# A change to a kernel

A Trainium2 kernel in raw Bass. Each change is traced through the code before it is run; then its result is given, and at the end why.

## The inputs

From the reference program:

~~~python
D_MODEL = 1024
BATCH = 1
SEQ = 2048
DEPTH = 2
CHUNK = 64
N_META = 16
Q_BLOCK = 128
N_MIXERS = 2
MLA_HEADS = 16
QK_NOPE = 64
QK_ROPE = 32
V_HEAD = 64
Q_LORA = 384
KV_LORA = 256
MLA_WIDTH = MLA_HEADS * V_HEAD
MLA_IN = Q_LORA + KV_LORA + QK_ROPE + MLA_WIDTH
ROPE_BASE = 10000.0
CONV_WIDTH = D_MODEL
CONV_K = 3
CONV_IN = 4 * CONV_WIDTH
DN_ALPHA = (2 * DEPTH) ** 0.25
DN_BETA = (8 * DEPTH) ** -0.25
N_MLA_LAYERS = (DEPTH + 1) // 2
N_CONV_LAYERS = DEPTH // 2
LN_EPS = 1e-5
RMS_EPS = 1e-6
NEG_INF = -1e30
kernel_name = 'chunked_mla_shortconv_deepnorm_trunk'
_drawn_inputs = setup_inputs
def setup_inputs(seed: int = 0) -> dict:
    key = jax.random.key(seed)
    ks = jax.random.split(key, 20)
    f32 = jnp.float32
    nrm = lambda k, shape, s: jax.random.normal(k, shape, f32) * s
    x = nrm(ks[0], (BATCH, SEQ, D_MODEL), 1.0)
    offset = jax.random.randint(ks[1], (BATCH, 1), 0, 8, dtype=jnp.int32) * CHUNK
    positions = (offset + jnp.arange(SEQ, dtype=jnp.int32)[None, :]).astype(jnp.int32)
    meta_tokens = nrm(ks[2], (N_META, D_MODEL), 1.0)
    ln_g = 1.0 + nrm(ks[3], (DEPTH, D_MODEL), 0.02)
    ln_b = nrm(ks[4], (DEPTH, D_MODEL), 0.02)
    mla_w_in = nrm(ks[5], (N_MLA_LAYERS, D_MODEL, MLA_IN), D_MODEL ** -0.5)
    mla_q_norm_g = 1.0 + nrm(ks[6], (N_MLA_LAYERS, Q_LORA), 0.02)
    mla_w_uq = nrm(ks[7], (N_MLA_LAYERS, Q_LORA, MLA_HEADS * (QK_NOPE + QK_ROPE)), Q_LORA ** -0.5)
    mla_kv_norm_g = 1.0 + nrm(ks[8], (N_MLA_LAYERS, KV_LORA), 0.02)
    mla_w_uk = nrm(ks[9], (N_MLA_LAYERS, KV_LORA, MLA_HEADS * QK_NOPE), KV_LORA ** -0.5)
    mla_w_uv = nrm(ks[10], (N_MLA_LAYERS, KV_LORA, MLA_HEADS * V_HEAD), KV_LORA ** -0.5 * DN_BETA)
    mla_w_o = nrm(ks[11], (N_MLA_LAYERS, MLA_WIDTH, D_MODEL), MLA_WIDTH ** -0.5 * DN_BETA)
    conv_w_in = nrm(ks[12], (N_CONV_LAYERS, D_MODEL, CONV_IN), D_MODEL ** -0.5)
    conv_w = nrm(ks[13], (N_CONV_LAYERS, CONV_K, CONV_WIDTH), CONV_K ** -0.5)
    conv_w_out = nrm(ks[14], (N_CONV_LAYERS, CONV_WIDTH, D_MODEL), CONV_WIDTH ** -0.5 * DN_BETA)
    return {'x': x, 'positions': positions, 'meta_tokens': meta_tokens,
            'ln_g': ln_g, 'ln_b': ln_b,
            'mla_w_in': mla_w_in, 'mla_q_norm_g': mla_q_norm_g, 'mla_w_uq': mla_w_uq,
            'mla_kv_norm_g': mla_kv_norm_g, 'mla_w_uk': mla_w_uk, 'mla_w_uv': mla_w_uv,
            'mla_w_o': mla_w_o,
            'conv_w_in': conv_w_in, 'conv_w': conv_w, 'conv_w_out': conv_w_out}
def setup_inputs(seed=0):
    import zlib
    import numpy as np
    out = dict(_drawn_inputs(seed))
    spreads = {}
    factors = {'meta_tokens': 8.0,
     'mla_w_in': 5.577,
     'mla_q_norm_g': 8.0,
     'mla_w_uq': 6.371,
     'mla_kv_norm_g': 8.0,
     'mla_w_uk': 6.791,
     'mla_w_uv': 5.574,
     'mla_w_o': 5.581}
    for name, (base, spread) in spreads.items():
        noise = np.random.default_rng([zlib.crc32(name.encode()), seed]).standard_normal(out[name].shape)
        drawn = base * np.exp(spread * noise) if base else spread * noise
        out[name] = __import__('jax').numpy.asarray(drawn.astype(out[name].dtype))
    for name, factor in factors.items():
        out[name] = (out[name] * factor).astype(out[name].dtype)
    return out
~~~

## The kernel

This version passes the check below. Parts that the changes do not touch are left out, as marked.

~~~python
import concourse.bass as bass
import numpy as np
from concourse import mybir
from collections import namedtuple
from contextlib import ExitStack
F32 = mybir.dt.float32
F32R = mybir.dt.float32r
I32 = mybir.dt.int32
ALU = mybir.AluOpType
ACT = mybir.ActivationFunctionType
AX = mybir.AxisListType.X
P = 128
D = 1024
KD = D // P
SEQ, META = 2048, 16
T = SEQ + META
PAD = P - META
TP = T + PAD
HEADS, NOPE, ROPE, VH = 16, 64, 32, 64
PAIRS = HEADS // 2
QL, KVL = 384, 256
KQ, KKV = QL // P, KVL // P
# ... lines 23 to 27 left out
HALF = 512
NT = SEQ // P
TURN = float(2 * np.pi)
TURN1 = 6.28125
TURN2 = float(np.float32(np.floor((TURN - TURN1) * 2**22) / 2**22))
TURN3 = TURN - TURN1 - TURN2
ROUND = 12582912.0
PI_BELOW = 3.1415925
# ... lines 36 to 38 left out
    return nc.tensor.matmul(out, w_lo, x_hi, start=False, stop=stop)
def round_hi(nc, out, x, zero):
    shape = list(x.shape)
    none = zero[:, 0:1] if len(shape) == 2 else zero[:, 0:1].rearrange("p (a b) -> p a b", b=1)
    return nc.gpsimd.tensor_tensor(out, x, none.to_broadcast(shape), ALU.add)
CA = 258
# ... lines 45 to 51 stand in the diff
def value_tiles(c):
    tiles = [(0, META)] + [(META + P * b, P) for b in range(SEQ // P)]
    return [(t0, n) for t0, n in tiles if c * CA < t0 + n <= c * CA + CA]
def outputs_of(kind, g):
    if kind == "z":
        return [("z", m, None, "ACT") for m in range(KD)]
    if g >= NCA:
# ... lines 59 to 62 left out
OUTS_OF = {(kind, g): [r for r, o in enumerate(OUTS) if o[:2] == (kind, g)] for kind, g in STEPS_P if kind != "p"}
TAKER = [o[5] for o in OUTS]
TAKEN = [TAKER[:r + 1].count(TAKER[r]) for r in range(len(OUTS))]
STAGE = 8
def stage_slots():
    slot, stores, after, at = [], [0] * STAGE, [], 0
    last, queries_stored = [None] * STAGE, []
    for o in OUTS:
        n = 2 if o[2] in "vr" else 1
        at = (at + n - 1) // n * n % STAGE
        used = range(at, at + n)
        after.append(sorted({last[s] for s in used if last[s] is not None}))
        for s in used:
            of = s if o[2] == "r" else at
# ... lines 77 to 81 left out
        at = (at + n) % STAGE
    return slot, after, [16 * n for n in stores], queries_stored
SLOT, SLOT_AFTER, STORED, QUERIES_STORED = stage_slots()
# ... lines 85 to 92 left out
    last, loads, free, value = [-1] * 4, [0] * 4, [], []
# ... lines 94 to 100 left out
PIECES_AT = {("p", 0): [("uk", 0), ("uk", 1)], ("o", 0): [("uv", 0), ("uv", 1)],
# ... lines 102 to 111 left out
def load_queries(sp, raw, h, queries, semaphore, parts=range(3)):
    qn_d, qc_d, qs_d = queries
    at = 32 * (h % 4)
    of = qn_d[h // 2, 64 * (h % 2):64 * (h % 2) + 64, :], qc_d[h // 4, at:at + 32, :], qs_d[h // 4, at:at + 32, :]
    for n in parts:
        sp.dma_start(raw[(0, 64, 96)[n]:(64, 96, P)[n], :], of[n]).then_inc(semaphore, 16)
def load_values(sp, raw_v, h, v_d, semaphore, parts=range(3)):
    cols = slice(h * VH, h * VH + VH)
    blocks = raw_v.rearrange("p (b d) -> p b d", d=VH)
    for n in parts:
        if n == 0:
            sp.dma_start(blocks[0:META, 0, :], v_d[0:META, cols]).then_inc(semaphore, 16)
        else:
            b = (n - 1) * (NT // 2)
            sp.dma_start(blocks[:, 1 + b:1 + b + NT // 2, :], v_d[META + P * b:META + P * b + T // 2 // P * P, cols].rearrange("(b p) c -> p b c", p=P)).then_inc(semaphore, 16)
def stage_p(nc, own, dram):
    x_a, w_x, w_uk, w_uv, w_uq, pos, rope_c, gains, ident_d, k_d, kr_d, v_d, queries, z_d = dram
    wx_hi, wx_lo, region, rot, stage = own.big_hi, own.big_lo, own.region, own.rot, own.stage
    work, small, w_raw = own.work, own.small, own.w_raw
    stored = own.stored
    with ExitStack() as ctx:
        sb = lambda n, s, d=F32: ctx.enter_context(nc.sbuf_tensor(n, s, d))
        sem = lambda n: ctx.enter_context(nc.semaphore(n))
        x_raw = own.x_raw.rearrange("p (k t) -> p k t", t=CA)
        x_hi, x_lo = sb("p_x_hi", [P, 2, KD, CA], F32R), sb("p_x_lo", [P, 2, KD, CA], F32R)
        means, g_sb, rc = own.means, own.gains, own.rope
# ... lines 138 to 149 stand in the diff
        consts_set, angle, sined = sem("p_consts_set"), sem("p_angle"), sem("p_sined")
# ... lines 151 to 157 stand in the diff
        LAST_P = 2 * NCA - 1
        tiles_of = lambda g: KKV if g < NCA else KQ
        copied_before = lambda g: KKV * min(g, NCA) + KQ * max(g - NCA, 0)
        latent_hi = lambda g: (region[:, LATENT:LATENT + KKV * T].rearrange("p (k t) -> p k t", t=T)[:, :, chunk_cols(g)] if g < NCA else
                               region[:, LATENT + g % 2 * KQ * CA:][:, 0:KQ * CA].rearrange("p (k t) -> p k t", t=CA))
        latent_lo = lambda g: (region[:, LATENT + KKV * T:LATENT + 2 * KKV * T].rearrange("p (k t) -> p k t", t=T)[:, :, chunk_cols(g)] if g < NCA else
                               region[:, LATENT + KKV * T + g % 2 * KQ * CA:][:, 0:KQ * CA].rearrange("p (k t) -> p k t", t=CA))
# ... lines 165 to 173 left out
                return region[:, UQ_AT[n] + lo * KQ * P:][:, 0:KQ * P]
            return region[:, ((2 * (name == "uv") + lo) * KKV + n) * D:][:, 0:D]
        def stage_of(r, rows=P):
            return stage[0:rows, SLOT[r] * CA:SLOT[r] * CA + (HALF if OUTS[r][2] == "v" else CA)]
        def bank_of(r, rows=P):
# ... lines 179 to 184 stand in the diff
            if g >= 2 and g - 2 <= LAST_P:
                eng.wait_ge(proj, 3 * (g - 2) + 3)
            elif g >= 2:
                eng.wait_ge(made, OUTS_OF["z", g - 2][-1] + 1)
        @block.sync
        def _(sp):
# ... lines 191 to 196 left out
            def load_x(g):
                sp.wait_ge(x_split, x_split_count(g - 1))
                sp.dma_start(x_raw[:, :, :], x_a[g % NCA]).then_inc(x_in, 16)
            def load_half_x0(n):
                sp.dma_start(x_raw[:, 4 * n:4 * n + 4, :], x_a[0, :, 4 * n:4 * n + 4, :]).then_inc(x0_in[n], 16)
            def store(r):
                kind, g, what, m, half, _ = OUTS[r]
                sp.wait_ge(taken[TAKER[r]], TAKEN[r])
                if what == "v":
                    t0, rows = value_tiles(g)[m]
                    to = v_d[t0:t0 + rows, half * HALF:half * HALF + HALF]
                else:
                    to = {"k": k_d, "q": queries[0], "r": queries[1], "z": z_d}[what][m, :, chunk_cols(g)]
# ... lines 210 to 223 stand in the diff
            load_piece(4)
            load_x(2)
            load_piece(5)
            load_piece(6)
# ... lines 228 to 238 stand in the diff
                        load_piece(next_piece)
                        next_piece += 1
                    continue
                if kind == "o" and g < LAST_P:
                    load_x(g + 3)
                if kind == "z" and g + 2 < 3 * NCA:
                    load_x(g + 2)
                if kind == "z" and g == KEYS_IN:
                    sp.wait_ge(kr_out, 16 * NCA)
                    for s in range(STAGE):
                        sp.wait_ge(stored[s], QUERIES_STORED[s])
                    sp.wait_ge(taken["DVE"], TAKEN[OUTS_OF["o", LAST_P][-1]])
                    sp.wait_ge(c_split, LAST_P + 1)
                    sp.dma_start(rot[64:96, :], kr_d).then_inc(first_in, 16)
                    for half in range(2):
                        sp.dma_start(rot[96 + 16 * half:112 + 16 * half, :], kr_d[16 - 16 * half:32 - 16 * half, :]).then_inc(first_in, 16)
                    sp.dma_start(rot[0:64, :], k_d[0, 0:64, :]).then_inc(first_in, 16)
                    load_values(sp, own.raw_v, 0, v_d, first_in)
                    sp.dma_start(own.ident[:, :], ident_d).then_inc(first_in, 16)
                if kind == "z" and g == QUERIES_IN:
                    sp.wait_ge(first_split, 2)
# ... lines 260 to 265 stand in the diff
                if g == LAST_P:
                    load_piece(next_piece)
                    next_piece += 1
            assert next_piece == len(PIECES), next_piece
        @block.gpsimd
        def _(pool):
            nc.gpsimd.memset(means[:, 0, :], 1.0 / KVL).then_inc(consts_set, 1)
            nc.gpsimd.memset(means[:, 1, :], 1.0 / QL).then_inc(consts_set, 1)
            steps = [0]
            def then(ins):
# ... lines 276 to 285 stand in the diff
                act.wait_ge(x_in, 16 * g)
                x_free(act, g)
                nc.scalar.activation(x_hi[:, g % 2], x_raw[:, :, :], ACT.Copy).then_inc(xh_done, 1)
            def split_weights(pieces):
                for name, n in pieces:
                    i = PIECE[name, n]
                    act.wait_ge(w_in[PIECES[i][2]], PIECE_IN[i])
                    if name == "uq":
                        act.wait_ge(made, OUTS_OF["o", NCA - 1][-1] + 1)
                    elif name == "x" and 8 <= n < 11:
                        act.wait_ge(proj, 3 * NCA)
                    elif name == "x" and n >= 11:
                        act.wait_ge(proj, 3 * (LAST_P + 1))
                    nc.scalar.activation(piece_to(i, 0), piece_raw(i), ACT.Copy).then_inc(w_hi_done, 1)
            def copies(g):
                for j in range(tiles_of(g)):
                    act.wait_ge(proj, 3 * g + j + 1)
# ... lines 303 to 312 stand in the diff
            def latent(g):
                act.wait_ge(normed, g + 1)
                nc.scalar.activation(latent_hi(g), craw[:, 0:tiles_of(g), :], ACT.Copy).then_inc(c_hi_done, 1)
# ... lines 316 to 323 stand in the diff
                act.wait_ge(x0_in[n], 16)
                nc.scalar.activation(x_hi[:, 0, 4 * n:4 * n + 4], x_raw[:, 4 * n:4 * n + 4, :], ACT.Copy).then_inc(xh_done, 1)
            def first_keys():
                act.wait_ge(first_in, FIRST_KEYS)
                act.wait_ge(made, OUTS_OF["o", LAST_P][-1] + 1)
                nc.scalar.activation(k_hi[:, 0, :], rot[:, :], ACT.Copy).then_inc(first_hi, 1)
                nc.scalar.activation(k_hi[64:P, 1, :], rot[64:P, :], ACT.Copy).then_inc(first_hi, 1)
            def first_queries():
                act.wait_ge(first_in, FIRST_KEYS + 48)
                nc.scalar.activation(q_hi[:, 0, :], rot[:, :], ACT.Copy).then_inc(first_hi, 1)
# ... lines 334 to 340 left out
            for kind, g in STEPS_P:
                if kind == "p":
                    if g == 0:
                        continue
                    if g == 1:
                        root(0)
                        split_x(2)
# ... lines 348 to 370 stand in the diff
                        take(r)
                    if kind == "o" and g < LAST_P:
                        root(g + 1)
                    for r in mine[1 if keys else 2:3 if keys else 4]:
                        take(r)
# ... lines 376 to 390 left out
        def _(pe):
            def bank_free(g, j):
                if g == 0:
                    return
                if g <= NCA and j == KKV:
                    pe.wait_ge(k_turned, 1 if g == 1 else g + 1)
# ... lines 397 to 406 left out
            def project(g, tiles=range(3)):
                if g:
                    pe.wait_ge(x_split, x_split_count(g))
                for j in tiles:
                    if g in (0, NCA):
                        pe.wait_ge(w_split, PIECE["x", j + 3 * (g >= NCA)] + 1)
# ... lines 413 to 472 left out
        def _(dve):
            steps = [0]
            def then(ins):
                steps[0] += 1
                ins.then_inc(dve_step, 1)
                dve.wait_ge(dve_step, steps[0])
            def split_x(g):
                dve.wait_ge(xh_done, x_hi_count(g))
                nc.vector.tensor_tensor(x_lo[:, g % 2], x_raw[:, :, :], x_hi[:, g % 2].bitcast(F32), ALU.subtract).then_inc(x_split, 1)
            def split_weights(pieces):
                for name, n in pieces:
                    i = PIECE[name, n]
                    dve.wait_ge(w_hi_done, i + 1)
                    nc.vector.tensor_tensor(piece_to(i, 1), piece_raw(i), piece_to(i, 0).bitcast(F32), ALU.subtract).then_inc(w_split, 1)
            def squares(g):
# ... lines 488 to 491 left out
                nc.vector.tensor_tensor(sq[:, 0:n, :], craw[:, 0:n, :], craw[:, 0:n, :], ALU.mult).then_inc(squared, 1)
            def keep_key():
                dve.wait_ge(proj, 3)
                dve.wait_ge(angle_step, 1)
                nc.vector.tensor_copy(kt, banks[:, 2, 0:CA]).then_inc(k_turned, 1)
# ... lines 497 to 514 stand in the diff
            def inverse(g):
                dve.wait_ge(rooted, g + 1)
                then(nc.vector.reciprocal(rt, rt))
            def newton(g):
                then(nc.vector.tensor_tensor(tmp, rt, rt, ALU.mult))
                then(nc.vector.tensor_tensor(tmp, tmp, ms, ALU.mult))
                then(nc.vector.tensor_scalar(tmp, tmp, -0.5, 1.5, ALU.mult, ALU.add))
                then(nc.vector.tensor_tensor(rt, rt, tmp, ALU.mult))
            def normalise(g):
                n, first = tiles_of(g), 0 if g < NCA else KKV
                for j in range(n):
                    last = nc.vector.scalar_tensor_tensor(craw[:, j, :], craw[:, j, :], g_sb[:, first + j:first + j + 1], rt, ALU.mult, ALU.mult)
                last.then_inc(normed, 1)
            def latent(g):
                dve.wait_ge(c_hi_done, g + 1)
# ... lines 530 to 537 stand in the diff
                            last = nc.vector.tensor_tensor(to[part:part + 64], bank_of(r)[part:part + 64], rot[table:table + 64, chunk_cols(OUTS[r][1])], ALU.mult)
                    last.then_inc(taken["DVE"], 1)
                else:
                    nc.vector.tensor_copy(stage_of(r), bank_of(r)).then_inc(taken["DVE"], 1)
            def split_half_x0(n):
                dve.wait_ge(xh_done, n + 1)
                part = slice(4 * n, 4 * n + 4)
                ins = nc.vector.tensor_tensor(x_lo[:, 0, part], x_raw[:, part, :], x_hi[:, 0, part].bitcast(F32), ALU.subtract)
                ins.then_inc(x_split, 1)
            def first_keys():
                dve.wait_ge(first_hi, 2)
                nc.vector.tensor_tensor(k_lo[:, 0, :], rot[:, :], k_hi[:, 0, :].bitcast(F32), ALU.subtract).then_inc(first_split, 1)
                nc.vector.tensor_tensor(k_lo[64:P, 1, :], rot[64:P, :], k_hi[64:P, 1, :].bitcast(F32), ALU.subtract).then_inc(first_split, 1)
            def first_queries():
                dve.wait_ge(first_hi, 3)
                nc.vector.tensor_tensor(q_lo[:, 0, :], rot[:, :], q_hi[:, 0, :].bitcast(F32), ALU.subtract).then_inc(first_split, 1)
# ... lines 554 to 562 left out
            for kind, g in STEPS_P:
                if kind == "p":
                    if g == 0:
                        continue
                    if g == 1:
                        mean_taken(0)
                        inverse(0)
                        newton(0)
                        normalise(0)
# ... lines 572 to 592 stand in the diff
                        then(nc.vector.tensor_scalar(rot[:, :], rot[:, :], SCALE, None, ALU.mult))
                    continue
                if kind == "z":
                    if g + 1 < 3 * NCA:
                        split_x(g + 1)
                    if g == KEYS_SPLIT:
# ... lines 599 to 602 left out
                mine = [r for r in OUTS_OF[kind, g] if TAKER[r] == "DVE"]
                chain = g < LAST_P
                extra = list(PIECES_AT.get((kind, g), ()))
                if g >= NCA:
# ... lines 607 to 613 left out
                    take(mine[1])
                    if chain:
                        newton(g + 1)
                        normalise(g + 1)
                    take(mine[2])
                    if chain:
                        latent(g + 1)
# ... lines 621 to 626 stand in the diff
                    take(r)
                if chain:
                    mean_taken(g + 1)
                for r in mine[first:first + 1]:
                    take(r)
                if chain:
                    inverse(g + 1)
# ... lines 634 to 651 left out
GROUND_P = 2 * P + KKV + KQ + 3
def own_memory(nc, ctx, outer, ident, ground, big_hi, big_lo):
    sb = lambda n, s, d=F32: ctx.enter_context(nc.sbuf_tensor(n, s, d))
    sem = lambda n: outer.enter_context(nc.semaphore(n))
# ... lines 656 to 658 left out
    rot, work, small, w_raw, x_raw, stage = (arena[:, sum(sizes[:n]):sum(sizes[:n + 1])] for n in range(6))
# ... lines 660 to 662 left out
    means, g_sb, rc = (ground[:, sum(sizes) + at:sum(sizes) + to] for at, to in ((0, 2 * P), (2 * P, 2 * P + KKV + KQ), (2 * P + KKV + KQ, GROUND_P)))
    return Own(region, big_hi, big_lo, rot, work, small, w_raw, x_raw, stage, means.rearrange("p (a c) -> p a c", c=P), g_sb, rc, ground[:, sum(sizes):], raw_v, o_b, o_t, p, ident,
               [sem(f"stored{i}") for i in range(STAGE)],
# ... lines 666 to 719 left out
    last = [letter for letter, late in zip(order, lagging) if late]
# ... lines 721 to 732 left out
def stage_b(nc, own, dram):
    k_d, v_d, queries, z_d, w_o, o_d, r_d, g_d = dram
    ident, wo_hi, wo_lo, raw, raw_v, p, o_b, o_t = own.ident, own.big_hi, own.big_lo, own.rot, own.raw_v, own.p, own.o_b, own.o_t
    stored = own.stored
    k_hi, k_lo, q_hi, q_lo = first_parts(own)
    raw_w = own.work[:, 0:D]
    with ExitStack() as ctx:
        sb = lambda n, s, d=F32: ctx.enter_context(nc.sbuf_tensor(n, s, d))
        sem = lambda n: ctx.enter_context(nc.semaphore(n))
# ... lines 742 to 766 left out
        half = lambda n: slice(64 * (n % 2), 64 * (n % 2) + 64)
# ... lines 768 to 774 left out
        def _(sp):
# ... lines 776 to 803 left out
            def sums(h):
                sp.wait_ge(r_done, h + 1)
                sp.dma_start(r_d[h:h + 1, META:T].rearrange("a (j p) -> p (a j)", p=P), r_sb[:, h % 2, 0:NT], allow_slow_non_contiguous=True).then_inc(r_out, 16)
                sp.dma_start(r_d[h:h + 1, 0:META].rearrange("a p -> p a"), r_sb[0:META, h % 2, NT:], allow_slow_non_contiguous=True).then_inc(r_out, 16)
            def last_sums():
                sp.wait_ge(r_copied, 1)
                sp.dma_start(r_d[HEADS - 1:HEADS, META:T].rearrange("a (j p) -> (a j) p", p=P), r_t[0:NT, :]).then_inc(r_out, 16)
# ... lines 811 to 818 left out
            def meta_sums():
                sp.wait_ge(r_out, 32 * HEADS)
                for e in range(2):
                    sp.dma_start(own.meta[64 * e:64 * e + 64, META_SUMS], r_d[HEADS - 2 + e:HEADS - 1 + e, 0:META].to_broadcast([64, META])).then_inc(own.meta_in, 16)
            def ungated(m):
                pair = m // 4
                if m == 0:
                    for s in range(STAGE):
                        sp.wait_ge(stored[s], STORED[s])
# ... lines 828 to 836 left out
                for e in range(2):
                    sp.dma_start(raw_gate[64 * e:64 * e + 64, 2], r_d[2 * pair + e:2 * pair + e + 1, gate_cols(m)].to_broadcast([64, GATE])).then_inc(gate_in, 16)
# ... lines 839 to 870 left out
        def _(pool):
# ... lines 872 to 881 left out
            for par in range(2):
                nc.gpsimd.tensor_tensor(v[:, par, 0, :], none, none, ALU.add).then_inc(sums_set, 1)
            def gate(m):
                pool.wait_ge(gate_in, 64 * (m + 1))
                nc.gpsimd.tensor_tensor(raw_gate[:, 1], raw_gate[:, 1], raw_gate[:, 2], ALU.mult).then_inc(weighted, 1)
                pool.wait_ge(weighted, m + 1)
                nc.gpsimd.tensor_tensor(raw_gate[:, 0], raw_gate[:, 0], raw_gate[:, 1], ALU.mult).then_inc(gated, 1)
                pool.wait_ge(gated, m + 1)
            def split_keys(h):
# ... lines 891 to 894 left out
                nc.gpsimd.tensor_tensor(k_lo[0:64, h % 2, :], raw[0:64, :], k_hi[0:64, h % 2, :].bitcast(F32), ALU.subtract).then_inc(k_split, 1)
                pool.wait_ge(k_split, h)
            def split_queries(h):
                pool.wait_ge(raw_in, queries_loaded(h))
                hi_then(round_hi(nc, q_hi[:, h % 2, :], raw[:, :], zero))
                nc.gpsimd.tensor_tensor(q_lo[:, h % 2, :], raw[:, :], q_hi[:, h % 2, :].bitcast(F32), ALU.subtract).then_inc(q_split, 1)
                pool.wait_ge(q_split, h)
            def split_values(h):
# ... lines 903 to 908 left out
                nc.gpsimd.tensor_tensor(v[:, h % 2, 1:, VH:], raw_v_blocks[:, 1:], v[:, h % 2, 1:, 0:VH].bitcast(F32), ALU.subtract).then_inc(v_split, 1)
                pool.wait_ge(v_split, h)
            def split_weights(k):
                pool.wait_ge(raw_v_in, 48 * (k + 1) + 16 * (k + 1))
                hi_then(round_hi(nc, wo_hi[:, k], raw_w, zero))
                nc.gpsimd.tensor_tensor(wo_lo[:, k], raw_w, wo_hi[:, k].bitcast(F32), ALU.subtract).then_inc(wo_split, 1)
                pool.wait_ge(wo_split, k + 1)
# ... lines 916 to 928 left out
        def _(act):
            act.wait_ge(sums_set, 4)
            nc.scalar.activation(v[:, 0, 1:, 0:VH], raw_v_blocks[:, 1:], ACT.Copy).then_inc(first_hi, 1)
            nc.scalar.activation(v[0:META, 0, 0, 0:VH], raw_v_blocks[0:META, 0], ACT.Copy).then_inc(first_hi, 1)
            for letter, n in SCALAR_STEPS:
                if letter == "E":
# ... lines 935 to 939 left out
                    if n == FIRST_STAGED:
                        for s in range(STAGE):
                            act.wait_ge(stored[s], STORED[s])
# ... lines 943 to 947 left out
                elif letter == "H":
                    if n == LAST_SUMS_AT:
                        act.wait_ge(r_turned, 1)
                        nc.scalar.activation(r_t, banks[0:NT + 1, 0, 0:P], ACT.Copy).then_inc(r_copied, 1)
# ... lines 952 to 957 left out
                    nc.scalar.activation(turned(pt_hi, g, u, nb)[:, :, tile_columns(u, j)], tb[:, n % 2, 0:nb, 0:rows], ACT.Copy).then_inc(pt_hi_done, 1)
                else:
                    w = unit_width(n)
                    act.wait_ge(pv_done, UNIT_ENDS[n] + 1)
                    nc.scalar.activation(o_b[half(n), 0:w], ob[64:P, 0:w], ACT.Copy).then_inc(o_copied, 1)
# ... lines 963 to 1014 left out
        def _(dve):
            steps = [0]
            def then(ins):
                steps[0] += 1
                ins.then_inc(dve_step, 1)
                dve.wait_ge(dve_step, steps[0])
# ... lines 1021 to 1129 left out
def stage_cde(nc, ident, ground, big, o_out, r_out, gate_out, meta, meta_in, dram):
    x_rows, og_d, o_d, z_d, r_d, ln, h_d, h_t_d, w_conv, taps_d, s_d, g_d, w_out, ln_e, out = dram
    wo_hi, wo_lo = (big[:, n * KD * D:(n + 1) * KD * D].rearrange("p (k c) -> p k c", c=D) for n in range(2))
    with ExitStack() as ctx:
        sb = lambda n, s, d=F32: ctx.enter_context(nc.sbuf_tensor(n, s, d))
        sem = lambda n: ctx.enter_context(nc.semaphore(n))
        part = lambda a, at, n: a[:, at:at + n]
        rows_first = sb("d_rows_first", [P, 4 * KH * WD], F32R)
        gt, g_tiles = sb("c_gt", [P, 4 * KD * P], F32R), sb("c_g", [P, 3 * KD * P], F32R)
        small, tiles = sb("c_small", [P, 9 * P]), sb("c_tiles", [P, 6 * D])
# ... lines 1140 to 1218 left out
        def _(sp):
# ... lines 1220 to 1354 left out
            for half in range(2):
                cols = slice(half * HALF, half * HALF + HALF)
# ... lines 1357 to 1361 left out
        def _(act):
# ... lines 1363 to 1370 left out
            def root(i):
                n = tokens(i)[1]
                act.wait_ge(var_done, i + 1)
                nc.scalar.activation(stats[0:n, i % 2, 15:16], stats[0:n, i % 2, 14:15], ACT.Sqrt).then_inc(rooted, 1)
# ... lines 1375 to 1501 left out
        def _(pe):
            def project(i):
                n = tokens(i)[1]
                pe.wait_ge(gt_split, 2 * i + 2)
                for half in range(2):
                    if i >= 2:
                        pe.wait_ge(y_done, 2 * (i - 2) + half + 1)
                    cols = slice(half * HALF, half * HALF + HALF)
# ... lines 1510 to 1513 left out
            def project_last(i):
                pe.wait_ge(gt_split, 2 * i + 2)
                pe.wait_ge(y_done, 2 * (i - 2) + 2)
                for k in range(KD):
                    for half in range(2):
                        cols = slice(half * HALF, half * HALF + HALF)
# ... lines 1520 to 1542 left out
            for n, m in DORDER:
# ... lines 1544 to 1563 left out
                for k in range(KH):
                    cols = slice(k * P, k * P + P)
# ... lines 1566 to 1586 left out
        def _(dve):
            steps = [0]
            def then(ins):
                steps[0] += 1
                ins.then_inc(dve_step, 1)
                dve.wait_ge(dve_step, steps[0])
            def gate(i):
                n = tokens(i)[1]
                dve.wait_ge(*raw_loaded(i))
                nc.vector.tensor_tensor(z_raw(i)[:, 0:n], z_raw(i)[:, 0:n], r_raw(i)[:, 0:n], ALU.mult).then_inc(weighted, 1)
                dve.wait_ge(weighted, i + 1)
                nc.vector.tensor_tensor(last_raw(i)[:, 0:n], last_raw(i)[:, 0:n], z_raw(i)[:, 0:n], ALU.mult).then_inc(gated, 1)
            def gate_lo(i):
                n = tokens(i)[1]
                dve.wait_ge(gt_hi_done, 2 * i + 1)
                nc.vector.tensor_tensor(gt_lo[:, i % 2, 0:KD - 1, 0:n], gated_raw(i)[:, :, 0:n], gt_hi[:, i % 2, 0:KD - 1, 0:n].bitcast(F32), ALU.subtract).then_inc(gt_split, 1)
                dve.wait_ge(gt_hi_done, 2 * i + 2)
                nc.vector.tensor_tensor(gt_lo[:, i % 2, KD - 1, 0:n], last_raw(i)[:, 0:n], gt_hi[:, i % 2, KD - 1, 0:n].bitcast(F32), ALU.subtract).then_inc(gt_split, 1)
            def residual(i):
# ... lines 1606 to 1610 left out
                for half in range(2):
                    cols = slice(half * HALF, half * HALF + HALF)
# ... lines 1613 to 1616 left out
                    nc.vector.scalar_tensor_tensor(y[i % 3][0:n, cols], rows[i % 3][0:n, cols], ALPHA, y_ps(i, half)[0:n], ALU.mult, ALU.add).then_inc(y_done, 1)
# ... lines 1618 to 1626 left out
            def sum_window(p, i):
# ... lines 1628 to 1636 left out
                nc.vector.tensor_tensor(to, a, b, ALU.subtract).then_inc(h_summed, 1)
# ... lines 1638 to 1652 left out
            def weights_lo(n, m):
                dve.wait_ge(w_hi_done, W_AT[n, m])
                nc.vector.tensor_tensor(w_lo[m], w_of(n, m), w_hi[m].bitcast(F32), ALU.subtract).then_inc(w_split, 1)
            def rows_lo(p, m):
                dve.wait_ge(h_hi_done, 7 * p + FIRST_USE.index(m) + 1)
                nc.vector.tensor_tensor(h_lo[m], h_of(m), h_hi[m].bitcast(F32), ALU.subtract).then_inc(h_split, 1)
            def make_c11(n):
# ... lines 1660 to 1666 left out
                nc.vector.tensor_tensor((gate_b if n % 2 else cu)[:, first], u[:, 0], bank(n, 2), ALU.add).then_inc(c11, 1)
            def make_c22(n):
                dve.wait_ge(made, MADE_AT[n, 5])
                dve.wait_ge(u_copied, 3 * n + 3)
                nc.vector.tensor_tensor(s[:, second] if n % 2 else u[:, 2], u[:, 2], bank(n, 5), ALU.add).then_inc(c22, 1)
            def make_c12(n):
                dve.wait_ge(made, MADE_AT[n, 3])
                nc.vector.tensor_tensor((gate_b if n % 2 else cu)[:, second], u[:, 1], bank(n, 3), ALU.add).then_inc(c12, 1)
            def make_cu(n, half):
                if half == 0:
                    dve.wait_ge(made, MADE_AT[n, 4])
                    dve.wait_ge(c11, n + 1)
                    nc.vector.tensor_tensor(cu[:, first], cu[:, first], bank(n, 4), ALU.mult).then_inc(cu_made, 1)
                else:
                    dve.wait_ge(c22, n + 1)
                    dve.wait_ge(c12, n + 1)
                    nc.vector.tensor_tensor(cu[:, second], cu[:, second], u[:, 2], ALU.mult).then_inc(cu_made, 1)
            def convolve(q):
# ... lines 1685 to 1687 left out
                for i in (1, 2):
                    nc.vector.scalar_tensor_tensor(to, cu[:, i:i + DSTEP], tap(q, i), to, ALU.mult, ALU.add).then_inc(tapped, 1)
                    dve.wait_ge(tapped, 2 * q + i)
            def gate_out_of(q):
                to = y_d[:, q % 2]
                dve.wait_ge(c12, 2 * q + 2)
                nc.vector.tensor_tensor(to, to, gate_b[:, 2:], ALU.mult).then_inc(d_gated, 1)
                dve.wait_ge(d_gated, q + 1)
                dve.wait_ge(silued, 2 * q + 2)
                nc.vector.tensor_tensor(to, to, s[:, 2:], ALU.mult).then_inc(g_made, 1)
            def later_lo(i, par):
                dve.wait_ge(e_gt_hi_done, i * 2 + (par + 1))
                nc.vector.tensor_tensor(e_gt_lo[:, par], later_gt[par], e_gt_hi[:, par].bitcast(F32), ALU.subtract).then_inc(e_gt_split, 1)
            def later_weights_lo(piece):
                k, half = LATER_PIECES[piece]
                dve.wait_ge(e_w_hi_done, piece + 1)
                nc.vector.tensor_tensor(e_lo[piece], later_w[:, k, half * HALF:half * HALF + HALF], e_hi[piece].bitcast(F32), ALU.subtract).then_inc(e_w_split, 1)
            def later_norm(i, par, last=False):
# ... lines 1706 to 1713 left out
                for half in range(2):
                    cols = slice(half * HALF, half * HALF + HALF)
                    dve.wait_ge(e_wo_done, t * 2 + (half + 5))
                    nc.vector.scalar_tensor_tensor(e_y[:, par, cols], e_rows[:, par, cols], ALPHA, e_ps(par, half), ALU.mult, ALU.add).then_inc(e_y_done, 1)
# ... lines 1718 to 1721 left out
                if last:
                    for half in range(2):
                        cols = slice(half * HALF, half * HALF + HALF)
# ... lines 1725 to 1805 left out
def lay_out(x, positions, meta_tokens, ln_g, ln_b, mla_w_in, mla_q_norm_g, mla_w_uq, mla_kv_norm_g,
            mla_w_uk, mla_w_uv, mla_w_o, conv_w_in, conv_w, conv_w_out):
    f32 = np.float32
    own = np.ascontiguousarray
    h = np.concatenate([meta_tokens, x[0]], 0)
    h_t = own(h.T).reshape(KD, P, T)
    w_in = mla_w_in[0]
    kr = w_in[:, QL + KVL:QL + KVL + ROPE]
    swapped = lambda w: np.concatenate([w[..., ROPE // 2:], w[..., :ROPE // 2]], -1)
# ... lines 1815 to 1825 stand in the diff
    return {
        "x_a": own(h_t.reshape(KD, P, NCA, CA).transpose(2, 1, 0, 3)),
        "w_x": own(w_x.reshape(KD, P, 14, P).transpose(2, 1, 0, 3)).reshape(14, P, KD * P),
        "pos": own(np.concatenate([np.arange(-META, 0, dtype=positions.dtype), positions[0]])[None]),
        "rope_c": rope_c,
        "gains": own(np.concatenate([mla_kv_norm_g[0].reshape(KKV, P).T, mla_q_norm_g[0].reshape(KQ, P).T], 1)),
        "ident": np.eye(P, dtype=f32),
# ... lines 1833 to 1841 left out
def program(nc, ins, out):
    scratch = lambda n, s: nc.dram_tensor(n, s, F32, kind="Internal").ap()
    k_d, kr_d, v_d, z_d = scratch("keys", [PAIRS, P, T]), scratch("rope_keys", [ROPE, T]), scratch("values", [T, D]), scratch("gates", [KD, P, T])
# ... lines 1845 to 1848 left out
    with ExitStack() as ctx:
        ident = ctx.enter_context(nc.sbuf_tensor("identity", [P, P], F32))
        ground = ctx.enter_context(nc.sbuf_tensor("ground", [P, GROUND], F32))
# ... lines 1852 to 1860 left out
def kernel(**inputs):
# ... lines 1862 to 1865 left out
    ins = {n: nc.dram_tensor(n, a.shape, mybir.dt.from_np(a.dtype), kind="ExternalInput").ap() for n, a in arrays.items()}
# ... lines 1867 to 1870 left out
~~~

## The check

Each version is built for the chip and then run in the instruction-level simulator with its race detector on. The run must end, and the outputs must be finite and agree with the reference within bounds. A version can fail by a data race, a semaphore race, a deadlock, NaN or inf, wrong values, a read of memory that it has not written, or a refusal by the build. The simulator fills memory that was never written with NaN and refuses most reads of bytes that still belong to an earlier tile.

## Change 1, to the kernel above

~~~diff
--- before.py
+++ after.py
@@ -45,7 +45,7 @@
 NCA = T // CA
 STEPS_P = [("p", 0)] + [s for g in range(2 * NCA - 1) for s in (("p", g + 1), ("o", g))] + \
           [("o", 2 * NCA - 1)] + [("z", g) for g in range(2 * NCA, 3 * NCA)]
-HALF_T = T // 2
+QUARTER = T // 4
 QT = HEADS * (NOPE + ROPE) // P
 def chunk_cols(g):
     return slice(g % NCA * CA, g % NCA * CA + CA)
@@ -138,12 +138,14 @@
         banks = ctx.enter_context(nc.psum_tensor("p_banks", [P, 8, HALF], F32))
         craw, sq = (work[:, n * KQ * CA:(n + 1) * KQ * CA].rearrange("p (k t) -> p k t", t=CA) for n in range(2))
         ms, rt, tmp, kt, ksh, krs = (small[:, n * CA:n * CA + CA] for n in range(6))
-        ppos = small[:, 0:4 * CA].bitcast(I32)
-        ang, turns = stage[:, 0:HALF_T], stage[:, HALF_T:T]
+        ppos = small[:, 0:QUARTER].bitcast(I32)
+        ang, turns, turned_by = (rot[:, n * QUARTER:(n + 1) * QUARTER] for n in range(3))
+        sines, minus_sines = (stage[:, (2 + n) * QUARTER:(3 + n) * QUARTER] for n in range(2))
         k_hi, k_lo, q_hi, q_lo = first_parts(own)
         uk_hi, uk_lo = region[:, 0:KKV * D], region[:, KKV * D:2 * KKV * D]
         const_in, x_in = sem("p_const_in"), sem("p_x_in")
         x0_in, rot_doubled = [sem(f"p_x0_in{i}") for i in range(2)], sem("p_rot_doubled")
+        rot_first, rot_rest = sem("p_rot_first"), sem("p_rot_rest")
         first_in, first_hi, first_split = (sem("p_first_" + n) for n in ("in", "hi", "split"))
         x_hi_count = x_split_count = lambda g: g + 2
         w_in, w_hi_done, w_split = [sem(f"p_w_in{i}") for i in range(4)], sem("p_w_hi_done"), sem("p_w_split")
@@ -151,7 +153,7 @@
         xh_done, x_split = sem("p_xh_done"), sem("p_x_split")
         proj, c_taken, squared, mean, ms_done, rooted = (sem("p_" + n) for n in ("proj", "c_taken", "squared", "mean", "ms_done", "rooted"))
         normed, c_hi_done, c_split = sem("p_normed"), sem("p_c_hi_done"), sem("p_c_split")
-        k_turned, k_shifted, k_sum, kr_out = sem("p_k_turned"), sem("p_k_shifted"), sem("p_k_sum"), sem("p_kr_out")
+        k_turned, k_sum, kr_out = sem("p_k_turned"), sem("p_k_sum"), sem("p_kr_out")
         made, taken = sem("p_made"), {"ACT": sem("p_taken_act"), "DVE": sem("p_taken_dve")}
         dve_step, angle_step = sem("p_dve_step"), sem("p_angle_step")
         block = ctx.enter_context(nc.Block())
@@ -179,6 +181,12 @@
             return banks[0:rows, 4 + r % 4, 0:HALF if OUTS[r][2] == "v" else CA]
         def sines_of(r):
             return stage[:, (SLOT[r] + 1) * CA:(SLOT[r] + 2) * CA]
+        def stage_free(eng, r):
+            if 4 <= r < STAGE:
+                eng.wait_ge(rot_first, 64)
+                eng.wait_ge(rot_rest, 192)
+            for s, n in SLOT_AFTER[r]:
+                eng.wait_ge(stored[s], n)
         def rows_of(r):
             return value_tiles(OUTS[r][1])[OUTS[r][3]][1] if OUTS[r][2] == "v" else P
         def x_free(eng, g):
@@ -210,14 +218,22 @@
                 sp.dma_start(to, stage_of(r, rows_of(r))).then_inc(stored[SLOT[r]], 16)
                 if what == "r":
                     sp.dma_start(queries[2][m, :, chunk_cols(g)], sines_of(r)).then_inc(stored[SLOT[r] + 1], 16)
+            def turn_tables(n, landed):
+                cols = slice(n * QUARTER, (n + 1) * QUARTER)
+                cos, sin, minus_sin = sines[32 * n:32 * n + 16, :], sines[32 * n + 16:32 * n + 32, :], minus_sines[32 * n + 16:32 * n + 32, :]
+                for at, table in ((0, cos), (16, cos), (64, sin), (80, minus_sin)):
+                    sp.dma_start(rot[at:at + 16, cols], table).then_inc(landed, 16)
+            def store_key(c):
+                sp.wait_ge(k_sum, c + 1)
+                sp.dma_start(kr_d[:, chunk_cols(c)], krs[32 * (c % 2):32 * (c % 2) + 32, :]).then_inc(kr_out, 16)
             load_half_x0(0)
             load_piece(0)
             load_half_x0(1)
             sp.dma_start(rc[:, :], rope_c).then_inc(const_in, 16)
             sp.dma_start(g_sb[:, :], gains).then_inc(const_in, 16)
             load_piece(1)
-            for half in range(2):
-                sp.dma_start(ppos[64 * half:64 * half + 64, :], pos[:, half * HALF_T:half * HALF_T + HALF_T].to_broadcast([64, HALF_T])).then_inc(const_in, 16)
+            for n in range(4):
+                sp.dma_start(ppos[32 * n:32 * n + 32, :], pos[:, n * QUARTER:(n + 1) * QUARTER].to_broadcast([32, QUARTER])).then_inc(const_in, 16)
             load_piece(2)
             load_x(1)
             load_piece(3)
@@ -228,11 +244,16 @@
             next_piece = 7
             for kind, g in STEPS_P:
                 if kind == "p":
-                    for c in {0: (), 1: (0, 1)}.get(g, (g,) if g < NCA else ()):
-                        sp.wait_ge(k_sum, c + 1)
-                        sp.dma_start(kr_d[:, chunk_cols(c)], krs[0:32, :]).then_inc(kr_out, 16)
+                    if g == 1:
+                        sp.wait_ge(sined, 2)
+                        turn_tables(0, rot_first)
+                        for n in range(1, 4):
+                            turn_tables(n, rot_rest)
+                    if 2 <= g < NCA:
+                        store_key(g)
                     if g == 2:
-                        sp.wait_ge(sined, 4)
+                        sp.wait_ge(rot_first, 64)
+                        sp.wait_ge(rot_rest, 192)
                         sp.dma_start(rot[32:64, :], rot[0:32, :]).then_inc(rot_doubled, 16)
                         sp.dma_start(rot[96:P, :], rot[64:96, :]).then_inc(rot_doubled, 16)
                     for i in range(LOADS_AT.get((kind, g), 0)):
@@ -260,6 +281,9 @@
                     load_queries(sp, rot, 0, queries, first_in)
                 for n, r in enumerate(OUTS_OF[kind, g]):
                     store(r)
+                    if kind == "o" and g == 0 and n == PAIRS - 1:
+                        store_key(0)
+                        store_key(1)
                     if n < LOADS_AT.get((kind, g), 0) and g != LAST_P:
                         load_piece(next_piece)
                         next_piece += 1
@@ -276,10 +300,18 @@
                 steps[0] += 1
                 ins.then_inc(angle_step, 1)
                 pool.wait_ge(angle_step, steps[0])
-            pool.wait_ge(const_in, 64)
+            pool.wait_ge(const_in, 96)
             then(nc.gpsimd.tensor_scalar(ang, ppos, float(META), rc[:, 0:1], ALU.add, ALU.mult))
             then(nc.gpsimd.tensor_scalar(turns, ang, 1 / TURN, rc[:, 1:2], ALU.mult, ALU.add))
             then(nc.gpsimd.tensor_scalar(turns, turns, ROUND, -ROUND, ALU.add, ALU.add))
+            for part in (TURN1, TURN2, TURN3):
+                then(nc.gpsimd.tensor_scalar(turned_by, turns, -part, None, ALU.mult))
+                then(nc.gpsimd.tensor_tensor(ang, ang, turned_by, ALU.add))
+            then(nc.gpsimd.tensor_scalar(ang, ang, rc[:, 2:3], None, ALU.add))
+            then(nc.gpsimd.tensor_scalar(turns, ang, 1 / TURN, ROUND, ALU.mult, ALU.add))
+            then(nc.gpsimd.tensor_scalar(turns, turns, -ROUND, -TURN, ALU.add, ALU.mult))
+            then(nc.gpsimd.tensor_tensor(ang, ang, turns, ALU.add))
+            nc.gpsimd.tensor_scalar(ang, ang, PI_BELOW, -PI_BELOW, ALU.min, ALU.max).then_inc(angle, 1)
         @block.scalar
         def _(act):
             def split_x(g):
@@ -303,10 +335,6 @@
                     if j == 0 and g:
                         act.wait_ge(c_split, g)
                     nc.scalar.activation(craw[:, j, :], banks[:, j, 0:CA], ACT.Copy).then_inc(c_taken, 1)
-            def shift_key(g):
-                if g < NCA:
-                    act.wait_ge(k_turned, g + 2)
-                    nc.scalar.activation(ksh[0:32, :], kt[64:96, :], ACT.Copy).then_inc(k_shifted, 1)
             def root(g):
                 act.wait_ge(ms_done, g + 1)
                 nc.scalar.activation(rt, ms, ACT.Sqrt).then_inc(rooted, 1)
@@ -316,8 +344,7 @@
             def take(r):
                 rows = rows_of(r)
                 act.wait_ge(made, r + 1)
-                for s, n in SLOT_AFTER[r]:
-                    act.wait_ge(stored[s], n)
+                stage_free(act, r)
                 nc.scalar.activation(stage_of(r, rows), bank_of(r, rows), ACT.Silu if OUTS[r][2] == "z" else ACT.Copy,
                                      scale=SCALE if OUTS[r][2] == "q" else 1.0).then_inc(taken["ACT"], 1)
             def split_half_x0(n):
@@ -348,23 +375,29 @@
                         latent(0)
                         copies(1)
                         act.wait_ge(angle, 1)
-                        for half in range(2):
-                            for part in range(2):
-                                nc.scalar.activation(rot[64 * part:64 * part + 32, half * HALF_T:half * HALF_T + HALF_T],
-                                                     ang[64 * half + 32 * part:64 * half + 32 * part + 32, :], ACT.Sin).then_inc(sined, 1)
-                        shift_key(0)
-                        shift_key(1)
+                        nc.scalar.activation(sines, ang, ACT.Sin).then_inc(sined, 1)
+                        nc.scalar.activation(minus_sines, ang, ACT.Sin, scale=-1.0).then_inc(sined, 1)
                         continue
                     split_x(g + 1)
                     split_weights(PIECES_AT.get((kind, g), ()))
                     copies(g)
-                    shift_key(g)
                 else:
                     mine = [r for r in OUTS_OF[kind, g] if TAKER[r] == "ACT"]
                     extra = list(PIECES_AT.get((kind, g), ()))
                     if kind == "z" and g + 1 < 3 * NCA:
                         split_x(g + 1)
                     keys = g < NCA
+                    if (kind, g) == ("o", 0):
+                        take(mine[0])
+                        root(1)
+                        take(mine[1])
+                        split_weights(extra)
+                        for r in mine[2:4]:
+                            take(r)
+                        latent(1)
+                        for r in mine[4:]:
+                            take(r)
+                        continue
                     if g == NCA:
                         split_weights(extra)
                     for r in mine[0:1 if keys else 2]:
@@ -497,18 +530,19 @@
             def rotate_key(g):
                 dve.wait_ge(proj, 3 * g + 3)
                 of = kt if g == 0 else banks[:, 2, 0:CA]
+                dve.wait_ge(rot_first, 64)
                 if g == 0:
-                    dve.wait_ge(sined, 4)
                     dve.wait_ge(k_turned, 1)
                 else:
                     dve.wait_ge(k_sum, g)
-                for part in (0, 64):
-                    last = nc.vector.tensor_tensor(kt[part:part + 32, :], of[part:part + 32], rot[part:part + 32, chunk_cols(g)], ALU.mult)
-                last.then_inc(k_turned, 1)
-                dve.wait_ge(k_shifted, g + 1)
-                if g:
-                    dve.wait_ge(kr_out, 16 * g)
-                nc.vector.tensor_tensor(krs[0:32, :], kt[0:32, :], ksh[0:32, :], ALU.subtract).then_inc(k_sum, 1)
+                if g >= 2:
+                    dve.wait_ge(rot_rest, 192)
+                nc.vector.tensor_tensor(kt[0:32, :], of[0:32], rot[0:32, chunk_cols(g)], ALU.mult)
+                nc.vector.tensor_tensor(ksh[0:32, :], of[64:96], rot[64:96, chunk_cols(g)], ALU.mult).then_inc(k_turned, 1)
+                dve.wait_ge(k_turned, g + 2)
+                if g >= 2:
+                    dve.wait_ge(kr_out, 16 * (g - 1))
+                nc.vector.tensor_tensor(krs[32 * (g % 2):32 * (g % 2) + 32, :], kt[0:32, :], ksh[0:32, :], ALU.subtract).then_inc(k_sum, 1)
             def mean_taken(g):
                 dve.wait_ge(mean, g + 1)
                 nc.vector.tensor_scalar(ms, banks[:, 3, 0:CA], RMS_EPS, None, ALU.add).then_inc(ms_done, 1)
@@ -530,8 +564,7 @@
                 nc.vector.tensor_tensor(latent_lo(g), craw[:, 0:tiles_of(g), :], latent_hi(g).bitcast(F32), ALU.subtract).then_inc(c_split, 1)
             def take(r):
                 dve.wait_ge(made, r + 1)
-                for s, n in SLOT_AFTER[r]:
-                    dve.wait_ge(stored[s], n)
+                stage_free(dve, r)
                 if OUTS[r][2] == "r":
                     for table, to in ((0, stage_of(r)), (64, sines_of(r))):
                         for part in (0, 64):
@@ -572,21 +605,11 @@
                         latent(0)
                         squares(1)
                         split_x(2)
-                        dve.wait_ge(angle_step, 3)
-                        for part in (TURN1, TURN2, TURN3):
-                            then(nc.vector.scalar_tensor_tensor(ang, turns, -part, ang, ALU.mult, ALU.add))
-                        then(nc.vector.tensor_scalar(ang, ang, rc[:, 2:3], None, ALU.add))
-                        then(nc.vector.tensor_scalar(turns, ang, 1 / TURN, ROUND, ALU.mult, ALU.add))
-                        then(nc.vector.tensor_scalar(turns, turns, -ROUND, -TURN, ALU.add, ALU.mult))
-                        then(nc.vector.tensor_tensor(ang, ang, turns, ALU.add))
-                        nc.vector.tensor_scalar(ang, ang, PI_BELOW, -PI_BELOW, ALU.min, ALU.max).then_inc(angle, 1)
                     else:
                         split_x(g + 1)
                         split_weights(PIECES_AT.get((kind, g), ()))
                         squares(g)
-                    if g == 1:
-                        rotate_key(0)
-                    if g < NCA:
+                    if 2 <= g < NCA:
                         rotate_key(g)
                     if g == NCA:
                         dve.wait_ge(rot_doubled, 32)
@@ -621,6 +644,20 @@
                     take(mine[3])
                     if g > NCA:
                         split_weights(extra)
+                    continue
+                if g == 0:
+                    take(mine[0])
+                    mean_taken(1)
+                    take(mine[1])
+                    inverse(1)
+                    split_weights(extra)
+                    newton(1)
+                    take(mine[2])
+                    normalise(1)
+                    take(mine[3])
+                    latent(1)
+                    rotate_key(0)
+                    rotate_key(1)
                     continue
                 first = 1
                 for r in mine[0:first]:
@@ -1815,11 +1852,10 @@
     w_x = np.concatenate([w_in[:, QL:QL + KVL], kr, kr, swapped(kr), swapped(kr), w_in[:, :QL], w_in[:, QL + KVL + ROPE:]], 1)
     half = np.power(f32(10000.0), -np.arange(0, ROPE, 2, dtype=f32) / f32(ROPE))
     rope_c = np.zeros((P, 3), f32)
-    for at in (0, 64):
+    for at in range(0, P, 32):
         rope_c[at:at + 32, 0] = np.concatenate([half, half])
-        rope_c[at + 32:at + 64, 0] = np.concatenate([half, -half])
-        rope_c[at:at + 32, 1] = 0.25
-        rope_c[at:at + 32, 2] = np.pi / 2
+        rope_c[at:at + 16, 1] = 0.25
+        rope_c[at:at + 16, 2] = np.pi / 2
     uq = mla_w_uq[0].reshape(KQ, P, HEADS, NOPE + ROPE)
     nope, rope = uq[..., :NOPE].reshape(KQ, P, PAIRS, P), uq[..., NOPE:].reshape(KQ, P, HEADS // 4, P)
     uq = np.stack([rope[:, :, n // 3] if n % 3 == 2 else nope[:, :, n // 3 * 2 + n % 3] for n in range(QT)])
~~~

### Trace

1. The diff, in order.
- `HALF_T` becomes `QUARTER` = 516.
- `ppos` becomes `small[:, 0:516]`. `ang`, `turns`, `turned_by` move to `rot[:, 0:1548]`. `sines`, `minus_sines` take `stage[:, 1032:2064]`.
- Semaphores `rot_first`, `rot_rest` are new; `k_shifted` goes.
- `stage_free` guards outputs 4 to 7.
- SP gains `turn_tables` (16 DMAs) and `store_key`. Position loads become four. Key stores alternate `krs` rows 0:32 and 32:64.
- In SP step ("o", 0), `store_key(0)` and `store_key(1)` follow output 7.
- Pool waits `const_in` 96 and does the whole angle reduction.
- ACT loses `shift_key`, does two Sin calls, and gets its own ("o", 0) order.
- DVE `rotate_key` writes `ksh` itself and waits on fewer key stores. Its ("o", 0) branch ends with `rotate_key(0)` and `rotate_key(1)`.
- `rope_c` is laid out in groups of 32 rows.

2. Constants. T = 2064, `CA` = 258, `NCA` = 8. `const_in` receives `rc` 16, `g_sb` 16 and four positions 64, so 96 is the full count. `ppos` covers `ms` and `rt`. `ms` is first written by `mean_taken(0)`. `keep_key` must precede it on DVE, because it has `dve.wait_ge(angle_step, 1)`. Its call lies among omitted lines. If it comes before the loop, Pool has read `ppos` by then.

3. Table values. Group n holds frequencies `half, half`; its first 16 rows get 0.25 turns and pi/2, so Sin gives cos, and the next 16 give sin. `turn_tables` puts cos in rows 0:16 and 16:32, sin in 64:80, minus sin in 80:96. The old tables were cos, cos, sin(half), sin(-half), which is the same. `scale=-1.0` keeps the argument inside plus or minus `PI_BELOW`. Product then add on Pool repeats the old fused arithmetic in fp32. The Pool operands are all SBUF, and `then` waits after each.

4. Does `turn_tables` overwrite `rot` while `ang` is read? SP waits `sined` 2, both Sin calls, which follow `angle`. Pool's uses of `turns` and `turned_by` finish before `angle`. Columns 0:2064 are covered by n = 0..3. `rot_first` gets 4 x 16 = 64, `rot_rest` 12 x 16 = 192; every wait is for a full count. Keys 0 and 1 use columns 0:516, exactly quarter 0. This closes.

5. Stage reuse. `sines` and `minus_sines` occupy slots 4 to 7. If the first eight outputs are the one-slot keys (lines 59 to 62 are omitted), r = 4..7 sit in slots 4..7, and `stage_free` waits for all 16 table DMAs. Outputs with r >= 8 follow through `stored` of those slots. `SLOT_AFTER` is empty for r < 8, so the new guard is the one needed.

6. Can ("o", 0) deadlock? SP at ("p", 1) waits `sined` 2. ACT reaches it through `copies(1)`, needing `c_split` 1 from DVE `latent(0)`, and through `split_x(2)`, whose load precedes the loop. In ("o", 0) DVE does take, `mean_taken(1)`, take, `inverse(1)`, weights, `newton(1)`, take, `normalise(1)`, take, `latent(1)`. ACT does take, `root(1)`, take, weights, two takes, `latent(1)`. `latent(1)` on ACT waits `normed` 2, issued before DVE waits `c_hi_done` 2. SP's `store_key(1)` waits `k_sum` 2, which needs only key outputs and those chains, not a value store. PE's bank 2 for g = 2 waits `k_turned` 3, given by `rotate_key(1)` before ("p", 2) on DVE. No cycle appears. That DVE owns exactly four outputs here depends on omitted lines, so it is not judged.

7. `rotate_key` operands. `ksh[0:32]` is written from PSUM rows 64:96 and `rot[64:96]`: one PSUM and one SBUF input. `krs[32:64]` takes inputs both starting at partition 0; only the output quadrant differs. `kt[0:32]` and `ksh` are written in order and the subtract waits on the second's `k_turned`, `g + 2`: 2 for g = 0, 3 for g = 1. `kt` is rewritten for g = 1 only after `k_sum` 1. This closes.

8. Now `krs` reuse. Could `rotate_key(2)` overwrite rows 0:32 while `store_key(0)` still reads them? The guard is `dve.wait_ge(kr_out, 16 * (g - 1))`, so 16 for g = 2. The increments on `kr_out` come from every `store_key`, 16 each. SP in ("o", 0) runs:
- `store_key(0)`: wait `k_sum` 1, DMA from rows 0:32.
- `store_key(1)`: wait `k_sum` 2, DMA from rows 32:64.
Nothing between them waits for the first DMA. Both may be in flight when DVE waits for 16.

9. Does 16 then prove that store 0 finished? The Trainium skill's DMA page says a DMA's 16 is made up of separate engine completions (on HWDGE, 16 - k is posted at once), and that two DMAs in flight on one semaphore can let a wait pass early. Both stores have 32 rows of 258 columns. Eight engine increments of each DMA already reach 16 while store 0 has engines outstanding. The same page denies FIFO completion per issuing engine, so issuing from SP does not repair it.

10. Is there another order from `store_key(0)` to `rotate_key(2)`? DVE's ("p", 2) work waits on ACT split counts, `proj` 9, `k_sum` 2, `rot_first` and `rot_rest`. Of the waits visible, none is downstream of `kr_out`; the only other printed wait on it is `sp.wait_ge(kr_out, 16 * NCA)` far later at `KEYS_IN`. Nothing printed closes it.

11. Middle and last trips. At g = 3 the wait is 32. Store 2 was released by `k_sum` 3, so three stores can have been issued. At g = 7 the wait is 96, while stores 0 to 6 may total 112. The old code waited `16 * g` when only g stores could have been issued, always the full total. The new wait is one store short of what can have been issued, at every g from 2 to 7.

12. Remaining places. Total `kr_out` is 8 x 16 = 128: keys 0 and 1 in ("o", 0), 2..7 in "p" steps, which meets the `KEYS_IN` wait. The `rot_doubled` copies wait both table semaphores. `x_in`, `stored[...]` and `w_in[...]` are not altered.

13. Ranking. The values, the tables and the visible waits agree. The fault is `kr_out`: a wait for 16 that increments of `store_key(0)` and `store_key(1)` can both meet, first at `rotate_key(2)`. It also leaves the write of `krs[0:32]` unordered with the DMA read, but the ambiguous semaphore wait is met first. The forecast is a semaphore race; a pass would need the second key store never to be outstanding with the first at that wait, which no printed line ensures.

Verdict before the run: it fails with a semaphore race (chance of passing: 10 in 100).

### Result

The version failed with a semaphore race.

~~~text
SemaphoreRace: DVE (I-6436) waits for semaphore $145 p_kr_out >= 16, which can be met by SP (I-112) (incremented it to 16) and also by SP (I-114) (incremented it to 32): on hardware the wait may pass after either.
~~~

## Trying a fix

Steps 8 and 9 found it: `rotate_key(2)` is the DVE wait for `p_kr_out` >= 16, and `store_key(0)` and `store_key(1)` match the SP increments to 16 and 32. The repair must count `krs` rows 0:32 and 32:64 on separate semaphores.

~~~diff
--- before.py
+++ after.py
@@ -154,5 +154,5 @@
         proj, c_taken, squared, mean, ms_done, rooted = (sem("p_" + n) for n in ("proj", "c_taken", "squared", "mean", "ms_done", "rooted"))
         normed, c_hi_done, c_split = sem("p_normed"), sem("p_c_hi_done"), sem("p_c_split")
-        k_turned, k_sum, kr_out = sem("p_k_turned"), sem("p_k_sum"), sem("p_kr_out")
+        k_turned, k_sum, kr_out = sem("p_k_turned"), sem("p_k_sum"), [sem(f"p_kr_out{i}") for i in range(2)]
         made, taken = sem("p_made"), {"ACT": sem("p_taken_act"), "DVE": sem("p_taken_dve")}
         dve_step, angle_step = sem("p_dve_step"), sem("p_angle_step")
@@ -226,5 +226,5 @@
             def store_key(c):
                 sp.wait_ge(k_sum, c + 1)
-                sp.dma_start(kr_d[:, chunk_cols(c)], krs[32 * (c % 2):32 * (c % 2) + 32, :]).then_inc(kr_out, 16)
+                sp.dma_start(kr_d[:, chunk_cols(c)], krs[32 * (c % 2):32 * (c % 2) + 32, :]).then_inc(kr_out[c % 2], 16)
             load_half_x0(0)
             load_piece(0)
@@ -266,5 +266,6 @@
                     load_x(g + 2)
                 if kind == "z" and g == KEYS_IN:
-                    sp.wait_ge(kr_out, 16 * NCA)
+                    for landed in kr_out:
+                        sp.wait_ge(landed, 16 * (NCA // 2))
                     for s in range(STAGE):
                         sp.wait_ge(stored[s], QUERIES_STORED[s])
@@ -542,5 +543,5 @@
                 dve.wait_ge(k_turned, g + 2)
                 if g >= 2:
-                    dve.wait_ge(kr_out, 16 * (g - 1))
+                    dve.wait_ge(kr_out[g % 2], 16 * (g // 2))
                 nc.vector.tensor_tensor(krs[32 * (g % 2):32 * (g % 2) + 32, :], kt[0:32, :], ksh[0:32, :], ALU.subtract).then_inc(k_sum, 1)
             def mean_taken(g):
~~~

Before `rotate_key(g)`, exactly `g // 2` stores of its parity can have been issued; the next follows `k_sum` `g + 1`, after the wait. Each wait is therefore a full count. With `NCA` = 8, each semaphore ends at 64, which `KEYS_IN` awaits twice. The patch takes one more semaphore. Remaining risks are an unprinted use of `kr_out` and a second fault, in the new tables or the ("o", 0) order, hidden by the first; both seem less likely than a pass. Chance of passing: 82 in 100.

The patched version passed the check.

The pass bears out one semaphore per half of `krs`: the patch cures the race at the cost of one semaphore, and store 1 may still be in flight when `rotate_key(2)` writes the other half. "The repair must count" them separately is too strong: at the same line, `16 * g` would also be a full count (not run). Stores 0 and 1 could still overlap each other, but from g = 2 on the subtract of `rotate_key(g)` would wait for store `g - 1` too. The patched version was not run on a chip. The four edits were tested only together.

## Why change 1 failed

An increment that a wait does not count is safe if ordered after the wait or after the counted increments. Those of `store_key(1)` are neither, by the printed waits; the Trainium skill's DMA page warns of such shared semaphores. Before the change `16 * g` counted every store that could be issued, and the next needed a later `k_sum`. A chip could be harmed too, since `krs[0:32]` could be overwritten while store 0 still reads it (not run).

The trace in hindsight. The forecast was right, and steps 8 and 9 decided it, with step 10 finding no other ordering.

Step 7 is false where it says "one PSUM and one SBUF input": for g = 0 `of` is `kt`, so both inputs are SBUF, both starting at partition 64. Step 3 is false in "`then` waits after each": the last Pool instruction, the `PI_BELOW` clamp, only increments `angle`.

Steps 2, 5 and 6 rested partly on left-out lines: the place of `keep_key()`, the one-slot outputs and DVE's share of them. The failing run settles that the `kr_out` wait was ambiguous. The patched version's pass supports those three steps in the simulator only.

To carry over. When a single buffer behind DMA stores becomes two and the reuse wait is relaxed by one store, check whether a later store on the same semaphore can be in flight at that wait. If it can, and nothing orders its increments after the counted ones, the count no longer proves that the older store finished.
